# A change to a kernel

A Trainium2 kernel in Tile. Each change is traced through the code before it is run; then its result is given, and at the end why.

## The inputs

From the reference program:

~~~python
D_MODEL = 1024
BATCH = 1
SEQ = 256
DEPTH = 2
HEAD_DIM = 64
A_HEADS = 6
A_KV_HEADS = 2
B_HEADS = 6
C_HEADS = 4
C_KV_HEADS = 2
MIX_WIDTH = HEAD_DIM * (A_HEADS + B_HEADS + C_HEADS)
PROJ_WIDTHS = (A_HEADS * HEAD_DIM, A_KV_HEADS * HEAD_DIM, A_KV_HEADS * HEAD_DIM,
               B_HEADS * HEAD_DIM, B_HEADS * HEAD_DIM, B_HEADS * HEAD_DIM,
               C_HEADS * HEAD_DIM, C_KV_HEADS * HEAD_DIM, C_KV_HEADS * HEAD_DIM)
PROJ_WIDTH = sum(PROJ_WIDTHS)
ROPE_THETA = 10000.0
GRID_W = 64
Q_BLOCK = 128
DILATED_PATTERNS = ((128, 1), (512, 4), (2048, 16))
LOCAL_HALF_WINDOW = 128
LOCAL_BLOCK = 128
PEER_HEADS = 8
N_KEYS = 128
N_EXPERTS = N_KEYS * N_KEYS
PEER_TOPK = 16
PEER_DK = 128
PEER_CHUNK = 128
NORM_EPS = 1e-6
NEG_INF = -1e30
ATTN_SCALE = HEAD_DIM ** -0.5
kernel_name = "hybrid_parallel_heads_peer_encoder"
_drawn_inputs = setup_inputs
def setup_inputs(seed: int = 0) -> dict:
    key = jax.random.key(seed)
    ks = jax.random.split(key, 12)
    f32 = jnp.float32
    nrm = lambda k, shape: jax.random.normal(k, shape, dtype=f32)
    return {
        "x": nrm(ks[0], (BATCH, SEQ, D_MODEL)),
        "attn_norm": 1.0 + 0.02 * nrm(ks[1], (DEPTH, D_MODEL)),
        "w_in": nrm(ks[2], (DEPTH, D_MODEL, PROJ_WIDTH)) * D_MODEL ** -0.5,
        "qk_gain": 1.0 + 0.02 * nrm(ks[3], (DEPTH, 3, 2, HEAD_DIM)),
        "sink_logits": 0.5 * nrm(ks[4], (DEPTH, C_HEADS)),
        "out_norm": 1.0 + 0.02 * nrm(ks[5], (DEPTH, MIX_WIDTH)),
        "w_out": nrm(ks[6], (DEPTH, MIX_WIDTH, D_MODEL)) * MIX_WIDTH ** -0.5,
        "ffn_norm": 1.0 + 0.02 * nrm(ks[7], (DEPTH, D_MODEL)),
        "peer_wq": nrm(ks[8], (DEPTH, D_MODEL, PEER_HEADS * PEER_DK)) * D_MODEL ** -0.5,
        "peer_keys": nrm(ks[9], (DEPTH, PEER_HEADS, 2, N_KEYS, PEER_DK // 2)) * (PEER_DK // 2) ** -0.5,
        "peer_u": nrm(ks[10], (DEPTH, N_EXPERTS, D_MODEL)) * D_MODEL ** -0.5,
        "peer_v": nrm(ks[11], (DEPTH, N_EXPERTS, D_MODEL)) * PEER_HEADS ** -0.5,
    }
def setup_inputs(seed=0):
    import zlib
    import numpy as np
    out = dict(_drawn_inputs(seed))
    spreads = {}
    factors = {'sink_logits': 8.0}
    for name, (base, spread) in spreads.items():
        noise = np.random.default_rng([zlib.crc32(name.encode()), seed]).standard_normal(out[name].shape)
        drawn = base * np.exp(spread * noise) if base else spread * noise
        out[name] = __import__('jax').numpy.asarray(drawn.astype(out[name].dtype))
    for name, factor in factors.items():
        out[name] = (out[name] * factor).astype(out[name].dtype)
    return out
~~~

## The kernel

This version passes the check below. Parts that the changes do not touch are left out, as marked.

~~~python
import math
from contextlib import ExitStack
import concourse.bass as bass
import concourse.tile as tile
from concourse import mybir
from concourse._compat import with_exitstack
F32 = mybir.dt.float32
I32 = mybir.dt.int32
BF = mybir.dt.bfloat16
U32 = mybir.dt.uint32
AF = mybir.ActivationFunctionType
OP = mybir.AluOpType
# ... lines 13 to 18 stand in the diff
C_ID = 0
C_IO = 128
C_BB = 144
C_BC = 656
# ... lines 23 to 41 stand in the diff
    CON = cp.tile([128, C_END - C_BB], F32, name="CON")
    CI = cp.tile([128, C_BB], F32, name="CI")
    ident = CI[:, C_ID:C_ID + 128]
    iota = CI[:, C_IO:C_IO + 16]
    biasB = CON[:, 0:512].rearrange("p (b k) -> p b k", b=2)
    biasC = CON[:, 512:1024].rearrange("p (b k) -> p b k", b=2)
    tab = CON[:, 1024:1536].rearrange("p (b t d) -> p b t d", b=2, t=4)
# ... lines 49 to 56 stand in the diff
    FG = cp.tile([128, 1024], F32, name="FG")
    GA = cp.tile([128, 24], F32, name="GA")
    SK = cp.tile([128, 4], F32, name="SK")
# ... lines 60 to 88 stand in the diff
            nc.sync.dma_start(GA, gains[l])
        g = QG[l] = big(f"qkg{l}")
        nc.sync.dma_start(g[:, :768], qkg[l].partition_broadcast(128))
    def load_late(l):
        nc.sync.dma_start(KEYS, keys[l])
        nc.sync.dma_start(SK, sinks[l].partition_broadcast(128))
        nc.sync.dma_start(FG, ffn_gain[l].partition_broadcast(128))
    def rope_tables(l):
        gv = QG[l][:, :768].rearrange("p (w s d) -> p w s d", w=2, s=6)
        for b in range(2):
            for m in range(3):
                for w in range(2):
                    t = 2 * (m > 0) + w
                    nc.vector.tensor_tensor(
                        out=RT[:, b, w, 2 * m:2 * m + 2, :], in0=gv[:, w, 2 * m:2 * m + 2, :],
                        in1=tab[:, b, t:t + 1, :].to_broadcast([128, 2, 64]), op=OP.mult)
                    nc.vector.tensor_scalar(RT[:, b, w, 2 * m, :], RT[:, b, w, 2 * m, :],
                                            0.125, None, OP.mult)
    def rsqrt(a, n, name, tag="rs_r"):
        t = sp.tile([128, n], I32, tag="rs_i", name=f"{name}_i")
        w = sp.tile([128, n], F32, tag="rs_w", name=f"{name}_w")
        h = sp.tile([128, n], F32, tag="rs_h", name=f"{name}_h")
        r = sp.tile([128, n], F32, tag=tag, name=f"{name}_r")
        nc.vector.tensor_scalar(t, a.bitcast(I32), 1, None, OP.logical_shift_right)
        nc.vector.tensor_scalar(h, a, -0.5, None, OP.mult)
        nc.vector.tensor_scalar(t, t, -1.0, float(0x5F3759DF), OP.mult, OP.add)
        src = t.bitcast(F32)
        for _ in range(3):
# ... lines 117 to 122 left out
            src = r
        return r
    def rms_of(src, name, tag="rs_r"):
        sq = big(f"{name}_sq")
        ss = sp.tile([128, 2], F32, tag="ss", name=f"{name}_ss")
        for z in range(2):
            nc.scalar.activation(sq[:, z * 512:(z + 1) * 512], src[:, z * 512:(z + 1) * 512], AF.Square,
                                 scale=1.0 / 32, accum_out=ss[:, z:z + 1])
        nc.vector.tensor_scalar(ss[:, 0:1], ss[:, 0:1], ss[:, 1:2], EPS, OP.add, OP.add)
        return rsqrt(ss[:, 0:1], 1, name, tag)
    def transposes(src, n, dst_evac, name):
        for j0 in range(0, n, 4):
            m = min(4, n - j0)
            p = ps(f"{name}_{j0}")
            for j in range(m):
                nc.tensor.transpose(p[:, j * 128:(j + 1) * 128],
                                    src[:, (j0 + j) * 128:(j0 + j + 1) * 128], ident)
            dst_evac(j0, m, p[:, :m * 128].rearrange("p (j t) -> p j t", t=128))
    HT = {}
    RH = {}
    def norm_h(l, b):
        h = big(f"hT{l}{b}")
        HT[l, b] = h.rearrange("p (k t) -> p k t", k=8)
        def ev(j0, m, p):
            nc.vector.tensor_tensor(out=HT[l, b][:, j0:j0 + m, :], in0=p,
                                    in1=GA[:, j0:j0 + m].unsqueeze(2).to_broadcast([128, m, 128]),
                                    op=OP.mult)
        transposes(X[:, b, :], 8, ev, f"hTp{l}{b}")
        RH[l, b] = rms_of(X[:, b, :], f"h{l}{b}", f"rh{b}")
    def qk_rope(raw, h0, nh, groups, b, name):
        cs = slice(h0 * 64, (h0 + nh) * 64)
        rawv = raw[:, cs].rearrange("p (h d) -> p h d", d=64)
        t1 = big(f"{name}_t1")
        t2 = big(f"{name}_t2")
        a1 = t1[:, :nh * 64].rearrange("p (h d) -> p h d", d=64)
# ... lines 158 to 168 stand in the diff
            q = 2 if s < 2 else 1
            e = 32 // q
            for c in range(q):
                for z in range(2):
                    o = c * 32 + z * e
                    i = c * 32 + (1 - z) * e
# ... lines 175 to 211 stand in the diff
    def keys_t(l, b, j0, j1):
        p = ps(f"kT{l}{b}{j0}")[:, :(j1 - j0) * 128]
        for j in range(j0, j1):
            nc.tensor.transpose(p[:, (j - j0) * 128:(j - j0 + 1) * 128],
                                KRAW[l, b][:, j * 128:(j + 1) * 128], ident)
        nc.scalar.activation(KT[:, j0:j1, b * 128:(b + 1) * 128], p.rearrange("p (j t) -> p j t", t=128), AF.Copy)
    QRAW = {}
    def proj_q(l, b):
        raw = QRAW[l, b] = big(f"qraw{l}{b}")
# ... lines 221 to 237 stand in the diff
        transposes(raw, 8, ev, f"qT{l}{b}")
        yield
    def pair_info(p):
        if p < 3:
            return 0, [(p + 3 * s, s) for s in range(2)]
        if p < 6:
            return 1, [(2 * (p - 3) + s, 2 + 2 * (p - 3) + s) for s in range(2)]
        return 2, [(p - 6 + 2 * s, 8 + s) for s in range(2)]
    KTILE = [0, 0, 0, 1, 2, 3, 4, 4]
# ... lines 247 to 258 stand in the diff
        def scores(g):
            SC[g] = [ps(f"sc{l}{b}{g}{s}") for s in range(2)]
            for i in range(2):
                pr = 2 * g + i
                for s in range(2):
                    nc.tensor.matmul(SC[g][s][:, i * 256:(i + 1) * 256], QT[s * 64:(s + 1) * 64, pr, :],
                                     KT[s * 64:(s + 1) * 64, KTILE[pr], :], start=True, stop=True)
        def softmax(g):
            P = PR[g] = big(f"P{l}{b}{g}").rearrange("p (j k) -> p j k", j=4)
            m = sp.tile([128, 4], F32, tag="am", name=f"m{l}{b}{g}")
            nm = sp.tile([128, 4], F32, tag="anm", name=f"nm{l}{b}{g}")
            ls = sp.tile([128, 4], F32, tag="als", name=f"l{l}{b}{g}")
            src = {}
            for i in range(2):
                kind, _ = pair_info(2 * g + i)
                for s in range(2):
                    j = 2 * i + s
                    sv = SC[g][s][:, i * 256:(i + 1) * 256]
                    if kind == 0:
                        nc.vector.tensor_reduce(out=m[:, j:j + 1], in_=sv, axis=AX.X, op=OP.max)
                        src[j] = sv
                    else:
                        bias = (biasB if kind == 1 else biasC)[:, b, :]
                        nc.vector.tensor_tensor_reduce(out=P[:, j, :], in0=sv, in1=bias, scale=1.0,
                                                       scalar=NEG, op0=OP.add, op1=OP.max,
                                                       accum_out=m[:, j:j + 1])
# ... lines 285 to 288 left out
            for j in range(4):
                nc.scalar.activation(P[:, j, :], src[j], AF.Exp, bias=nm[:, j:j + 1], scale=1.0,
                                     accum_out=ls[:, j:j + 1])
# ... lines 292 to 297 left out
        def divide(g):
            P = PR[g]
# ... lines 300 to 305 left out
        def values(g):
            P = PR[g]
# ... lines 308 to 314 left out
        def pv(g):
# ... lines 316 to 321 left out
            for pair in zip(lo, hi):
                for t in range(2):
                    for o, mt, vh, j in pair:
                        nc.tensor.matmul(mix[mt // 4][o * 64:o * 64 + 64, mt % 4, :], V[:, t, vh * 64:(vh + 1) * 64],
                                         PTT[g][:, t, j, :], start=(t == 0), stop=(t == 1),
                                         skip_group_check=True)
        RM = {}
        def leave(g):
            m0, m1 = GROUPS[g]
            for a, e in ((m0, min(m1, 4)), (max(m0, 4), m1)):
                if a >= e:
                    continue
                src = mix[a // 4][:, a % 4:a % 4 + e - a, :]
                nc.vector.tensor_tensor(out=mT[:, a:e, :], in0=src,
                                        in1=GA[:, 8 + a:8 + e].unsqueeze(2).to_broadcast([128, e - a, 128]),
                                        op=OP.mult)
                nc.scalar.activation(sq[:, a:e, :], src, AF.Square)
        def project(g):
            m0, m1 = GROUPS[g]
            if idle and g == 0:
                pw = pa.tile([128, 1024], F32, tag="hm", name=f"wo{l}{b}{g}")
                pz = [pw[:, 0:512], pw[:, 512:1024]]
            else:
                pz = [ps(f"wo{l}{b}{g}{z}") for z in range(2)]
            def norm():
                t = ps(f"mss{l}{b}{g}")
                for m in range(m0, m1):
                    nc.tensor.matmul(t[:, 0:1], sq[:, m, :], ones, start=(m == m0), stop=(m == m1 - 1))
                ss = sp.tile([128, 1], F32, tag="mss", name=f"mssb{l}{b}{g}")
                nc.vector.tensor_scalar(ss, t[:, 0:1], 1.0 / (128 * (m1 - m0)), EPS, OP.mult, OP.add)
                return rsqrt(ss, 1, f"mr{l}{b}{g}")
            if g == 2:
# ... lines 354 to 360 stand in the diff
                yield
            for z in range(2):
                xs = X[:, b, z * 512:(z + 1) * 512]
                nc.vector.scalar_tensor_tensor(out=xs, in0=pz[z], scalar=r[:, 0:1], in1=xs,
# ... lines 365 to 376 stand in the diff
        if idle:
# ... lines 378 to 407 stand in the diff
        yield from project(2)
        h2t = big(f"h2T{l}{b}").rearrange("p (k t) -> p k t", k=8)
        H2T[l, b] = h2t
        def ev(j0, m, p):
            nc.vector.tensor_tensor(out=h2t[:, j0:j0 + m, :], in0=p,
                                    in1=GA[:, 16 + j0:16 + j0 + m].unsqueeze(2).to_broadcast([128, m, 128]),
                                    op=OP.mult)
        transposes(X[:, b, :], 8, ev, f"h2Tp{l}{b}")
        yield
        RF[l, b] = rms_of(X[:, b, :], f"f{l}{b}", f"rf{b}")
        yield
    def mixer_in(l, b):
        H2[l, b] = pa.tile([128, 1024], F32, tag="hm", name=f"h2p{l}{b}")
        for z in range(2):
# ... lines 422 to 431 stand in the diff
        yield
        for val, idx, src, scr in lists:
            nc.vector.match_replace(out=scr, in_to_replace=val[:, 0:8], in_values=src, imm_value=NEG)
        yield
        for val, idx, src, scr in lists:
            nc.vector.max(out=val[:, 8:16], in_=scr)
        yield
        for val, idx, src, scr in lists:
            nc.vector.max_index(out=idx[:, 0:8], in_max=val[:, 0:8], in_values=src)
        yield
        for val, idx, src, scr in lists:
            nc.vector.max_index(out=idx[:, 8:16], in_max=val[:, 8:16], in_values=scr)
        yield
    def route(l, b, h0, n):
        nm = f"{l}{b}{h0}"
        pq = ps(f"rq{nm}")
# ... lines 448 to 458 stand in the diff
            for p in range(2):
                nc.tensor.matmul(pk[p][:, hh * 128:(hh + 1) * 128], q2[p * 64:(p + 1) * 64, hh * 128:(hh + 1) * 128],
                                 KEYS[p * 64:(p + 1) * 64, h0 + hh, :], start=True, stop=True)
        for p in range(2):
            nc.scalar.activation(sS[:, p, :n * 128], pk[p][:, :n * 128], AF.Copy, scale=RF[l, b][:, 0:1])
        yield
        val = sp.tile([128, 2, 2, 16], F32, tag="rval", name=f"rv{nm}")[:, :, :n]
        idx = sp.tile([128, 2, 2, 16], U32, tag="ridx", name=f"ri{nm}")[:, :, :n]
        scr = sp.tile([128, 2, 128], F32, tag="rscr", name=f"rscr{nm}", bufs=1)
        pos = sp.tile([128, 2, 16], U32, tag="rpos", name=f"rpos{nm}")[:, :n]
        FX = {}
        for hh in range(n):
            yield from top16(*[(val[:, p, hh, :], idx[:, p, hh, :], sS[:, p, hh * 128:(hh + 1) * 128], scr[:, p, :])
                               for p in range(2)])
            FX[hh] = sp.tile([128, 2, 16, 16], BF, tag="fx", name=f"fx{nm}{hh}")
            for p in range(2):
                nc.scalar.activation(FX[hh][:, p], idx[:, p, hh, :].unsqueeze(2).to_broadcast([128, 16, 16]),
                                     AF.Copy, scale=128.0 if p == 0 else 1.0)
            c = sp.tile([128, 112], F32, tag="rc", name=f"rc{nm}{hh}")
            nc.vector.tensor_tensor(out=c[:, :64].rearrange("p (a b) -> p a b", a=4),
                                    in0=val[:, 0, hh, 0:4].unsqueeze(2).to_broadcast([128, 4, 16]),
                                    in1=val[:, 1, hh, :].unsqueeze(1).to_broadcast([128, 4, 16]), op=OP.add)
            nc.vector.tensor_tensor(out=c[:, 64:].rearrange("p (a b) -> p a b", a=12),
                                    in0=val[:, 0, hh, 4:16].unsqueeze(2).to_broadcast([128, 12, 4]),
# ... lines 483 to 490 left out
        nc.vector.tensor_scalar(ib, pos, 48.0, -48.0, OP.max, OP.add)
        nc.vector.tensor_scalar(ib, ib, 2, None, OP.logical_shift_right)
        yield
        nc.vector.tensor_tensor(out=aw, in0=ia, in1=ib, op=OP.max)
        nc.vector.tensor_copy(ab[:, 0], aw)
        t1 = sp.tile([128, 2, 16], F32, tag="rt1", name=f"rt1{nm}")[:, :n]
        nc.vector.tensor_scalar(t1, aw, 4.0, 48.0, OP.mult, OP.add)
        nc.vector.scalar_tensor_tensor(out=t1, in0=aw, scalar=16.0, in1=t1, op0=OP.mult, op1=OP.min)
        nc.vector.tensor_tensor(out=ab[:, 1], in0=pos, in1=t1, op=OP.subtract)
        yield
        cs = slice(16 * h0, 16 * (h0 + n))
        for hh in range(n):
            eq = sp.tile([128, 2, 16, 16], BF, tag="eq", name=f"eq{nm}{hh}", bufs=1)
            nc.vector.tensor_tensor(out=eq, in0=ab[:, :, hh, :].unsqueeze(2).to_broadcast([128, 2, 16, 16]),
                                    in1=iox.unsqueeze(1).to_broadcast([128, 2, 16, 16]), op=OP.is_equal)
            yield
            nc.vector.tensor_tensor(out=eq, in0=eq, in1=FX[hh], op=OP.mult)
            yield
            nc.vector.tensor_reduce(out=EF[l, b][:, 16 * (h0 + hh):16 * (h0 + hh) + 16],
                                    in_=eq.rearrange("p w x k -> p k (w x)"), axis=AX.X, op=OP.add)
            yield
        ei = sp.tile([128, 32], I32, tag="ei", name=f"ei{nm}", bufs=4)
        nc.vector.tensor_copy(ei[:, :16 * n], EF[l, b][:, cs])
        for hh in range(n):
# ... lines 515 to 569 stand in the diff
            for g in list(gens):
                if next(g, 0) == 0:
                    gens.remove(g)
    def chain(*gens):
        for g in gens:
            for _ in g:
                yield 1
    def once(f, *a):
        f(*a)
        yield 1
    def steps(gen, n):
        for _ in range(n):
            if next(gen, 0) == 0:
                return
    def rest(gen):
        for _ in gen:
            pass
    HEADS = ((0, 1), (1, 1), (2, 2), (4, 2), (6, 2))
# ... lines 588 to 683 stand in the diff
    con = np.zeros((128, C_END), np.float32)
    con[:, C_ID:C_ID + 128] = np.eye(128, dtype=np.float32)
    con[:, C_IO:C_IO + 16] = np.arange(16)
    k = np.arange(256)
    bB = np.zeros((128, 2, 256), np.float32)
    bC = np.zeros((128, 2, 256), np.float32)
    tab = np.zeros((128, 2, 4, 64), np.float32)
    e = np.arange(64)
    f64 = (10000.0 ** (-np.arange(0, 64, 2) / 64.0)).astype(np.float32)
    f32 = (10000.0 ** (-np.arange(0, 32, 2) / 32.0)).astype(np.float32)
    for b in range(2):
        q = (p + 128 * b)[:, None]
        d = np.abs(q - k[None, :])
        cnt = np.zeros((128, 256))
        for w, r in ((128, 1), (512, 4), (2048, 16)):
            half = w // (2 * r)
            cnt += (d % r == 0) & (d // r <= half)
        bB[:, b] = np.where(cnt > 0, np.log(np.maximum(cnt, 1)), -1e30)
        bC[:, b] = np.where(d <= 128, 0.0, -1e30)
        pos = (p + 128 * b).astype(np.float32)[:, None]
        row, col = np.floor(pos / 64), pos % 64
        angA = np.where(e[None, :] < 32, row, col).astype(np.float32) * f32[e % 16][None, :]
        ang1 = pos * f64[e % 32][None, :]
        sgA = np.where(e % 32 < 16, -1.0, 1.0)
        sg1 = np.where(e < 32, -1.0, 1.0)
        tab[:, b, 0] = np.cos(angA.astype(np.float64))
        tab[:, b, 1] = np.sin(angA.astype(np.float64)) * sgA
        tab[:, b, 2] = np.cos(ang1.astype(np.float64))
        tab[:, b, 3] = np.sin(ang1.astype(np.float64)) * sg1
    con[:, C_BB:C_BB + 512] = bB.reshape(128, 512)
    con[:, C_BC:C_BC + 512] = bC.reshape(128, 512)
    con[:, C_TAB:C_TAB + 512] = tab.reshape(128, 512)
    return con
def kernel(x, attn_norm, w_in, qk_gain, sink_logits, out_norm, w_out, ffn_norm, peer_wq, peer_keys,
           peer_u, peer_v):
    import numpy as np
    import concourse.bacc as _bacc
    from concourse.bass_utils import run_bass_kernel_spmd as _run
    A = [np.asarray(t) for t in (x, attn_norm, w_in, qk_gain, sink_logits, out_norm, w_out, ffn_norm,
                                 peer_wq, peer_keys, peer_u, peer_v)]
    x, attn_norm, w_in, qk_gain, sink_logits, out_norm, w_out, ffn_norm, peer_wq, peer_keys, peer_u, peer_v = A
    L = w_in.shape[0]
    b = np.cumsum([0, 384, 128, 128, 384, 384, 384, 256, 128, 128])
    qa, ka, va, qb, kb, vb, qc, kc, vc = [w_in[:, :, b[i]:b[i + 1]] for i in range(9)]
# ... lines 728 to 735 stand in the diff
                            ffn_norm.reshape(L, 8, 128).transpose(0, 2, 1)], axis=2)
    e = np.arange(64)
    swA, sw1 = e ^ 16, e ^ 32
    g = qk_gain.reshape(L, 6, 64)
# ... lines 740 to 750 stand in the diff
        feeds[f"in_{name}_dram"] = a
        args.append(nc.dram_tensor(f"in_{name}_dram", a.shape, mybir.dt.from_np(a.dtype), kind="ExternalInput").ap())
    args.append(nc.dram_tensor("out_0_dram", (256, 1024), F32, kind="ExternalOutput").ap())
    with tile.TileContext(nc) as tc:
        tile_trunk(tc, *args)
    r = _run(nc, [feeds], core_ids=[0])
    return r.results[0]["out_0_dram"].reshape(1, 256, 1024)
~~~

## The check

Each version is built for the chip and then run in the instruction-level simulator with its race detector on. The run must end, and the outputs must be finite and agree with the reference within bounds. A version can fail by a data race, a semaphore race, a deadlock, NaN or inf, wrong values, a read of memory that it has not written, or a refusal by the build. The simulator fills memory that was never written with NaN and refuses most reads of bytes that still belong to an earlier tile. Tile gives a tile its slot at its first write; tiles of one tag take their slots in the order in which the code first writes them, while other ready work may be reordered; a deadlock over slots is found when the kernel is built.

## Change 1, to the kernel above

~~~diff
--- before.py
+++ after.py
@@ -13,6 +13,8 @@
 AX = mybir.AxisListType
 PSUM = bass.MemoryType.PSUM
 NEG = -3.0e38
+N8 = 15
+N4 = 9
 EPS = 1e-6
 NKV = 1280
 NK = 640
@@ -23,19 +25,23 @@
 C_TAB = 1168
 C_END = 1680
 @with_exitstack
-def tile_trunk(ctx: ExitStack, tc: tile.TileContext, x, wkv, wq_in, w_out, wq, keys, u0, u1, v0, v1,
+def tile_trunk(ctx: ExitStack, tc: tile.TileContext, x, wkv, wq_in, w_out, wq, keys, uv0, uv1,
                cons, qkg, sinks, gains, ffn_gain, out):
     nc = tc.nc
     L = wkv.shape[0]
     ctx.enter_context(tc.manual_schedule())
     cp = ctx.enter_context(tc.tile_pool(name="cp", bufs=1))
-    wp = ctx.enter_context(tc.tile_pool(name="wp", bufs=8))
-    t4 = ctx.enter_context(tc.tile_pool(name="t4", bufs=18))
+    wp = ctx.enter_context(tc.tile_pool(name="wp", bufs=N8))
+    t4 = ctx.enter_context(tc.tile_pool(name="t4", bufs=N4))
     sp = ctx.enter_context(tc.tile_pool(name="sp", bufs=2))
     pp = ctx.enter_context(tc.tile_pool(name="pp", bufs=4, space=PSUM))
     pa = ctx.enter_context(tc.tile_pool(name="pa", bufs=1, space=PSUM))
     def big(name):
         return t4.tile([128, 1024], F32, tag="t4", name=name)
+    def slab(name):
+        return wp.tile([128, 2048], F32, tag="w8", name=name)
+    def bank(tag, name):
+        return pa.tile([128, 512], F32, tag=tag, name=name)
     def ps(name):
         return pp.tile([128, 512], F32, tag="ps", name=name)
     X = cp.tile([128, 2, 1024], F32, name="X")
@@ -49,8 +55,6 @@
     iox = cp.tile([128, 16, 16], BF, name="iox")
     ones = cp.tile([128, 1], F32, name="ones")
     nc.vector.memset(ones, 1.0)
-    Z = cp.tile([128, 4, 4, 64], F32, name="Z")
-    nc.gpsimd.memset(Z, 0.0)
     KT = cp.tile([128, 5, 256], F32, name="KT")
     V = cp.tile([128, 2, NK], F32, name="V")
     KEYS = cp.tile([128, 8, 128], F32, name="KEYS")
@@ -60,29 +64,22 @@
     RT = cp.tile([128, 2, 2, 6, 64], F32, name="RT")
     QT = cp.tile([128, 8, 128], F32, name="QT")
     WKV, WQI, WO, WQ = {}, {}, {}, {}
-    def load_kv(l, ks=range(8)):
-        WKV.setdefault(l, [])
-        for k in ks:
-            t = wp.tile([128, NKV], F32, tag="wkv", name=f"wkv{l}_{k}")
-            nc.sync.dma_start(t, wkv[l, k * 128:(k + 1) * 128, :])
-            WKV[l].append(t)
-    def load_wq(l):
-        WQ[l] = []
-        for k in range(8):
-            t = big(f"wqr{l}_{k}")
-            nc.sync.dma_start(t, wq[l, k * 128:(k + 1) * 128, :])
-            WQ[l].append(t)
-    def keep_wq(l):
-        for k in range(8):
-            t = wp.tile([128, 1024], F32, tag="wq", name=f"wq{l}_{k}")
-            nc.scalar.activation(t, WQ[l][k], AF.Copy)
-            WQ[l][k] = t
-    def load_k(l, src, dst, tag, name):
-        dst[l] = []
-        for k in range(8):
-            t = wp.tile([128, NKV if tag == "wkv" else 1024], F32, tag=tag, name=f"{name}{l}_{k}")
-            nc.sync.dma_start(t[:, :1024], src[l, k * 128:(k + 1) * 128, :])
-            dst[l].append(t)
+    def load(src, dst, l, name, tiles):
+        for i in tiles:
+            t = slab(f"{name}{l}_{i}")
+            nc.sync.dma_start(t, src[l, i])
+            dst.setdefault(l, []).append(t)
+    def w_kv(l, k, c0, n):
+        if n == 256:
+            return WKV[l][2].rearrange("p (k c) -> p k c", k=8)[:, k, :]
+        i = (0 if c0 == 0 else 3) + k // 4
+        return WKV[l][i].rearrange("p (k c) -> p k c", k=4)[:, k % 4, :]
+    def w_qi(l, k, c):
+        return WQI[l][2 * c + k // 4].rearrange("p (k c) -> p k c", k=4)[:, k % 4, :]
+    def w_o(l, m, z):
+        return WO[l][m // 2].rearrange("p (m c) -> p m c", m=2)[:, m % 2, z * 512:(z + 1) * 512]
+    def w_q(l, k, h):
+        return WQ[l][h // 2].rearrange("p (k c) -> p k c", k=8)[:, k, (h % 2) * 128:(h % 2) * 128 + 128]
     QG = {}
     def load_small(l):
         if l:
@@ -158,11 +155,15 @@
         a2 = t2[:, :nh * 64].rearrange("p (h d) -> p h d", d=64)
         nc.scalar.activation(t1[:, :nh * 64], raw[:, cs], AF.Square, scale=0.125)
         ss = sp.tile([128, nh], F32, tag="qss", name=f"{name}_ss")
+        yield
         nc.vector.tensor_reduce(out=ss, in_=a1, axis=AX.X, op=OP.add)
         nc.vector.tensor_scalar(ss, ss, EPS, None, OP.add)
+        yield
         r = rsqrt(ss, nh, f"{name}_r")
+        yield
         nc.vector.tensor_tensor(out=rawv, in0=rawv, in1=r.unsqueeze(2).to_broadcast([128, nh, 64]),
                                 op=OP.mult)
+        yield
         for f, n, s in groups:
             nc.vector.tensor_tensor(out=a1[:, f:f + n, :], in0=rawv[:, f:f + n, :],
                                     in1=RT[:, b, 0, s:s + 1, :].to_broadcast([128, n, 64]), op=OP.mult)
@@ -175,37 +176,28 @@
                     nc.vector.tensor_tensor(out=a2[:, f:f + n, o:o + e], in0=rawv[:, f:f + n, i:i + e],
                                             in1=RT[:, b, 1, s:s + 1, o:o + e].to_broadcast([128, n, e]),
                                             op=OP.mult)
+            yield
         nc.vector.tensor_tensor(out=rawv, in0=a1, in1=a2, op=OP.add)
     KRAW = {}
     KCH = ((0, 512), (512, 256), (768, 512))
-    def proj_kv(l, b, early=False):
+    def proj_kv(l, b):
         raw = KRAW[l, b] = big(f"kraw{l}{b}")
-        r = RH[l, b][:, 0:1]
-        P = {}
-        if early:
-            for c0, n in KCH:
-                P[c0] = ps(f"pkv{l}{b}{c0}")
+        for c0, n in KCH:
+            p = ps(f"pkv{l}{b}{c0}")
             for k in range(8):
-                for c0, n in KCH:
-                    nc.tensor.matmul(P[c0][:, :n], HT[l, b][:, k, :], WKV[l][k][:, c0:c0 + n],
-                                     start=(k == 0), stop=(k == 7))
-                yield
-        for c0, n in KCH:
-            if not early:
-                P[c0] = ps(f"pkv{l}{b}{c0}")
-                for k in range(8):
-                    nc.tensor.matmul(P[c0][:, :n], HT[l, b][:, k, :], WKV[l][k][:, c0:c0 + n],
-                                     start=(k == 0), stop=(k == 7))
-                    if k % 2 == 1:
-                        yield
-            p = P[c0]
+                nc.tensor.matmul(p[:, :n], HT[l, b][:, k, :], w_kv(l, k, c0, n), start=(k == 0), stop=(k == 7))
+                if k % 2 == 1:
+                    yield
+            r = RH[l, b][:, 0:1]
             if c0 == 0:
                 nc.scalar.activation(raw[:, :512], p, AF.Copy, scale=r)
-                qk_rope(raw, 0, 8, ((0, 2, 1), (2, 6, 3)), b, f"kr{l}{b}")
+                yield
+                yield from qk_rope(raw, 0, 8, ((0, 2, 1), (2, 6, 3)), b, f"kr{l}{b}")
             elif c0 == 512:
                 nc.scalar.activation(raw[:, 512:640], p[:, :128], AF.Copy, scale=r)
                 nc.scalar.activation(V[:, b, :128], p[:, 128:256], AF.Copy, scale=r)
-                qk_rope(raw, 8, 2, ((0, 2, 5),), b, f"ks{l}{b}")
+                yield
+                yield from qk_rope(raw, 8, 2, ((0, 2, 5),), b, f"ks{l}{b}")
             else:
                 nc.scalar.activation(V[:, b, 128:], p, AF.Copy, scale=r)
             yield
@@ -221,17 +213,14 @@
         for c in range(2):
             p = ps(f"pq{l}{b}{c}")
             for k in range(8):
-                nc.tensor.matmul(p, HT[l, b][:, k, :], WQI[l][k][:, c * 512:(c + 1) * 512],
+                nc.tensor.matmul(p, HT[l, b][:, k, :], w_qi(l, k, c),
                                  start=(k == 0), stop=(k == 7))
                 if k == 7:
                     nc.scalar.activation(raw[:, c * 512:(c + 1) * 512], p, AF.Copy, scale=RH[l, b][:, 0:1])
                 yield
-    def warm(p, n):
-        for _ in range(n):
-            nc.tensor.matmul(p[:, :512], ident, CON[:, :512], start=True, stop=True)
     def rope_q(l, b):
         raw = QRAW[l, b]
-        qk_rope(raw, 0, 16, ((0, 6, 0), (6, 6, 2), (12, 4, 4)), b, f"qr{l}{b}")
+        yield from qk_rope(raw, 0, 16, ((0, 6, 0), (6, 6, 2), (12, 4, 4)), b, f"qr{l}{b}")
         yield
         def ev(j0, m, p):
             nc.scalar.activation(QT[:, j0:j0 + m, :], p, AF.Copy)
@@ -247,12 +236,10 @@
     H2, H2T = {}, {}
     GROUPS = ((0, 3), (3, 6), (6, 8))
     RF = {}
-    def attn(l, b, idle=False):
-        if idle:
-            mix = [pa.tile([128, 4, 128], F32, tag=f"acc{z}", name=f"mix{l}{b}{z}") for z in range(2)]
-        else:
-            mx = pa.tile([128, 8, 128], F32, tag="hm", name=f"mix{l}{b}")
-            mix = [mx[:, 0:4], mx[:, 4:8]]
+    def attn(l, b, filler=None):
+        idle = filler is not None
+        mix = [(bank(f"acc{z}", f"mix{l}{b}{z}") if idle else ps(f"mix{l}{b}{z}")).rearrange("p (m q) -> p m q", m=4)
+               for z in range(2)]
         mT = big(f"mT{l}{b}").rearrange("p (m q) -> p m q", m=8)
         sq = big(f"msq{l}{b}").rearrange("p (m q) -> p m q", m=8)
         SC, PR, PTT, SM = {}, {}, {}, {}
@@ -354,7 +341,7 @@
                 r = norm()
             for z in range(2):
                 for m in range(m0, m1):
-                    nc.tensor.matmul(pz[z], mT[:, m, :], WO[l][m][:, z * 512:(z + 1) * 512],
+                    nc.tensor.matmul(pz[z], mT[:, m, :], w_o(l, m, z),
                                      start=(m == m0), stop=(m == m1 - 1))
                 if g < 2 and z == 0:
                     r = norm()
@@ -365,12 +352,15 @@
                                                op0=OP.mult, op1=OP.add)
         def wait(n):
             if idle:
-                warm(pa.tile([128, 1024], F32, tag="hm", name="warm"), n)
+                steps(filler, n)
         scores(0)
+        yield
         softmax(0)
         yield
         scores(1)
+        yield
         softmax(1)
+        yield
         divide(0)
         wait(4)
         yield
@@ -378,30 +368,35 @@
             keys_t(l, 1, 4, 5)
         values(0)
         scores(2)
+        yield
         divide(1)
         softmax(2)
         yield
         pv(0)
         values(1)
         scores(3)
+        yield
         divide(2)
         softmax(3)
         yield
         pv(1)
         wait(1)
         values(2)
+        yield
         leave(0)
         divide(3)
         yield
         yield from project(0)
         pv(2)
         values(3)
+        yield
         leave(1)
         yield
         p1 = project(1)
         next(p1)
         yield
         pv(3)
+        yield
         leave(2)
         yield
         yield from p1
@@ -422,10 +417,11 @@
             hs = slice(z * 512, (z + 1) * 512)
             nc.vector.scalar_tensor_tensor(out=H2[l, b][:, hs], in0=X[:, b, hs], scalar=RF[l, b][:, 0:1],
                                            in1=FG[:, hs], op0=OP.mult, op1=OP.mult)
-    BEST, EF, EI, DOT, DONE = {}, {}, {}, {}, {}
+    BEST, EF, EI, DOT, DONE, GATE, ACT = {}, {}, {}, {}, {}, {}, {}
     def route_alloc(l, b):
-        BEST[l, b] = sp.tile([128, 8, 16], F32, tag="best", name=f"best{l}{b}", bufs=1)
+        BEST[l, b] = sp.tile([128, 8, 16], F32, tag="best", name=f"best{l}{b}")
         EF[l, b] = sp.tile([128, 128], F32, tag="ef", name=f"ef{l}{b}", bufs=1)
+        GATE[l, b] = sp.tile([128, 8, 16], F32, tag="gate", name=f"gate{l}{b}")
     def top16(*lists):
         for val, idx, src, scr in lists:
             nc.vector.max(out=val[:, 0:8], in_=src)
@@ -448,11 +444,12 @@
         for hh in range(n):
             h = h0 + hh
             for k in range(8):
-                nc.tensor.matmul(pq[:, hh * 128:(hh + 1) * 128], WQ[l][k][:, h * 128:(h + 1) * 128],
+                nc.tensor.matmul(pq[:, hh * 128:(hh + 1) * 128], w_q(l, k, h),
                                  H2T[l, b][:, k, :], start=(k == 0), stop=(k == 7))
             yield
         q2 = sp.tile([128, 256], F32, tag="q2", name=f"q2{nm}", bufs=1)
         nc.scalar.activation(q2[:, :n * 128], pq[:, :n * 128], AF.Copy)
+        yield
         sS = sp.tile([128, 2, 256], F32, tag="sS", name=f"sS{nm}", bufs=1)
         pk = [ps(f"rs{nm}{p}") for p in range(2)]
         for hh in range(n):
@@ -515,55 +512,51 @@
             EI[l, b, h0 + hh] = ei[:, 16 * hh:16 * hh + 16]
         DONE.setdefault((l, b), set()).update(range(h0, h0 + n))
         yield
-    GATE, IDT = {}, {}
-    def gates(l, b):
-        g = sp.tile([128, 8, 16], F32, tag="gate", name=f"gate{l}{b}", bufs=1)
-        s = sp.tile([128, 8], F32, tag="gs", name=f"gs{l}{b}")
-        nc.vector.tensor_tensor(out=g, in0=BEST[l, b], in1=BEST[l, b][:, :, 0:1].to_broadcast([128, 8, 16]),
-                                op=OP.subtract)
+        g = GATE[l, b][:, h0:h0 + n, :]
+        best = BEST[l, b][:, h0:h0 + n, :]
+        s = sp.tile([128, 2], F32, tag="gs", name=f"gs{nm}")[:, :n]
+        nc.vector.tensor_tensor(out=g, in0=best, in1=best[:, :, 0:1].to_broadcast([128, n, 16]), op=OP.subtract)
         nc.scalar.activation(g, g, AF.Exp)
+        yield
         nc.vector.tensor_reduce(out=s, in_=g, axis=AX.X, op=OP.add)
         nc.vector.reciprocal(s, s)
-        nc.vector.tensor_tensor(out=g, in0=g, in1=s.unsqueeze(2).to_broadcast([128, 8, 16]), op=OP.mult)
-        GATE[l, b] = g
-        p = ps(f"idt{l}{b}")
-        nc.tensor.transpose(p[:, :128], EF[l, b], ident)
-        IDT[l, b] = sp.tile([128, 128], I32, tag="idt", name=f"idt{l}{b}")
-        nc.vector.tensor_copy(IDT[l, b], p[:, :128])
-    def u_slot(l, b, s):
-        t = t4.tile([128, 1024], F32, tag="t4", name=f"u{l}{b}{s}")
-        nc.gpsimd.indirect_dma_start(out=t, out_offset=None, in_=u_rows[l],
+        nc.vector.tensor_tensor(out=g, in0=g, in1=s.unsqueeze(2).to_broadcast([128, n, 16]), op=OP.mult)
+        GATED.setdefault((l, b), set()).update(range(h0, h0 + n))
+        yield
+    GATED = {}
+    ROW, ACC = {}, {}
+    def fetch(l, b, s):
+        t = ROW[l, b, s] = slab(f"uv{l}{b}{s}")
+        nc.gpsimd.indirect_dma_start(out=t, out_offset=None, in_=uv_rows[l],
                                      in_offset=bass.IndirectOffsetOnAxis(ap=EI[l, b, s // 16][:, s % 16:s % 16 + 1], axis=0))
-        nc.vector.scalar_tensor_tensor(out=t, in0=t, scalar=1.0, in1=H2[l, b], op0=OP.mult, op1=OP.mult,
-                                       accum_out=DOT[l, b][:, s:s + 1])
-    ACTT = {}
-    def acts(l, b):
-        a = sp.tile([128, 128], F32, tag="act", name=f"act{l}{b}", bufs=1)
-        nc.scalar.activation(a, DOT[l, b], AF.Gelu)
-        nc.vector.tensor_tensor(out=a, in0=a, in1=GATE[l, b].rearrange("p h k -> p (h k)"), op=OP.mult)
-        p = ps(f"actT{l}{b}")
-        nc.tensor.transpose(p[:, :128], a, ident)
-        ACTT[l, b] = sp.tile([128, 4, 32], F32, tag="actT", name=f"aT{l}{b}", bufs=1)
-        nc.vector.tensor_copy(ACTT[l, b], p[:, :128].rearrange("p (g t) -> p g t", g=4))
-    def z_cols(l, b, tt):
-        nc.scalar.activation(Z[:, tt % 4, :, 31:32], ACTT[l, b][:, :, tt:tt + 1], AF.Copy)
-    def v_group(l, b, tt, acc):
-        rows = []
-        for g in range(4):
-            t = t4.tile([128, 1024], F32, tag="t4", name=f"v{l}{b}{tt}_{g}")
-            c = g * 32 + tt
-            nc.gpsimd.indirect_dma_start(out=t, out_offset=None, in_=v_rows[l],
-                                         in_offset=bass.IndirectOffsetOnAxis(ap=IDT[l, b][:, c:c + 1], axis=0))
-            rows.append(t)
-        z = Z[:, tt % 4]
-        for h in range(2):
-            for g in range(4):
-                nc.tensor.matmul(acc[h][32 * g:32 * g + 32, :], z[:, g, 31 - tt:63 - tt],
-                                 rows[g][:, h * 512:(h + 1) * 512], start=(tt == 0), stop=(tt == 31),
-                                 skip_group_check=True, tile_position=(0, 32 * g))
-        if tt + 4 < 32:
-            z_cols(l, b, tt + 4)
-    u_rows, v_rows = (u0, u1), (v0, v1)
+        nc.vector.scalar_tensor_tensor(out=t[:, :1024], in0=t[:, :1024], scalar=1.0, in1=H2[l, b], op0=OP.mult,
+                                       op1=OP.mult, accum_out=DOT[l, b][:, s:s + 1])
+    DG = {}
+    def weigh(l, b, s):
+        a = ACT[l, b]
+        nc.scalar.activation(a[:, s:s + 2], DOT[l, b][:, s:s + 2], AF.Gelu)
+        gate = GATE[l, b].rearrange("p h k -> p (h k)")
+        for i in range(s, s + 2):
+            nc.scalar.activation(a[:, i:i + 1], a[:, i:i + 1], AF.Copy, scale=gate[:, i:i + 1])
+        for i in range(s, s + 2):
+            d = DG[l, b, i] = sp.tile([128, 128], F32, tag="dg", name=f"dg{l}{b}{i}", bufs=6)
+            nc.scalar.activation(d, ident, AF.Copy, scale=a[:, i:i + 1])
+    def gather_up(l, b, s):
+        for i in range(s, s + 2):
+            for h in range(2):
+                nc.tensor.matmul(ACC[l, b][h], DG[l, b, i], ROW[l, b, i][:, 1024 + h * 512:1536 + h * 512],
+                                 start=(i == 0), stop=(i == 127), skip_group_check=True)
+    def settle(l, b):
+        for z in range(2):
+            xs = X[:, b, z * 512:(z + 1) * 512]
+            nc.vector.tensor_tensor(out=xs, in0=xs, in1=ACC[l, b][z], op=OP.add)
+            if l == L - 1:
+                nc.sync.dma_start(out[b * 128:(b + 1) * 128, z * 512:(z + 1) * 512], xs)
+    def open_block(l, b):
+        DOT[l, b] = sp.tile([128, 128], F32, tag="dot", name=f"dot{l}{b}")
+        ACT[l, b] = sp.tile([128, 128], F32, tag="act", name=f"act{l}{b}")
+        mixer_in(l, b)
+    uv_rows = (uv0, uv1)
     def run(*gens):
         gens = list(gens)
         while gens:
@@ -588,96 +581,82 @@
     nc.sync.dma_start(X[:, 0, :], x[0:128, :])
     nc.sync.dma_start(CI, cons[:, :C_BB])
     nc.sync.dma_start(GA, gains[0])
-    load_kv(0, range(0, 2))
+    load(wkv, WKV, 0, "wkv", (0, 1))
     nc.sync.dma_start(X[:, 1, :], x[128:256, :])
-    load_kv(0, range(2, 4))
+    load(wkv, WKV, 0, "wkv", (2,))
     nc.sync.dma_start(CON[:, 1024:], cons[:, C_TAB:])
     load_small(0)
-    load_kv(0, range(4, 8))
-    load_k(0, wq_in, WQI, "wq", "wqi")
+    load(wkv, WKV, 0, "wkv", (3, 4))
+    load(wq_in, WQI, 0, "wqi", range(4))
     nc.sync.dma_start(CON[:, :1024], cons[:, C_BB:C_TAB])
     load_late(0)
     nc.vector.tensor_copy(iox, iota.unsqueeze(2).to_broadcast([128, 16, 16]))
     norm_h(0, 0)
-    kv = proj_kv(0, 0, True)
-    steps(kv, 3)
+    kv = proj_kv(0, 0)
+    steps(kv, 4)
     norm_h(0, 1)
-    steps(kv, 3)
     rope_tables(0)
-    rest(chain(kv, proj_q(0, 0)))
+    run(kv)
+    rest(proj_q(0, 0))
     rp = rope_q(0, 0)
-    steps(rp, 1)
     keys_t(0, 0, 0, 4)
     keys_t(0, 0, 4, 5)
     for l in range(L):
         if l:
             norm_h(l, 1)
-        rest(proj_kv(l, 1))
+        load(w_out, WO, l, "wo", range(4))
+        kv = proj_kv(l, 1)
         if l == 0:
-            rest(rp)
+            run(kv, rp)
+        else:
+            rest(kv)
+        load(wq, WQ, l, "wq", range(4))
         keys_t(l, 1, 0, 4)
-        load_k(l, w_out, WO, "wkv", "wo")
-        load_wq(l)
-        rest(attn(l, 0, True))
         pq1 = proj_q(l, 1)
+        rest(attn(l, 0, pq1))
+        route_alloc(l, 0)
+        rq = chain(*[route(l, 0, *h) for h in HEADS])
+        def routed(h, b):
+            while len(GATED.get((l, b), ())) < min(h + 1, 8):
+                steps(rq, 1)
+        while 0 not in DONE.get((l, 0), ()):
+            steps(rq, 1)
+            steps(pq1, 1)
+        rest(pq1)
+        open_block(l, 0)
+        bg = chain(rope_q(l, 1), attn(l, 1))
         for b in range(2):
-            DOT[l, b] = sp.tile([128, 128], F32, tag="dot", name=f"dot{l}{b}", bufs=1)
+            ACC[l, b] = [bank(f"acc{z}", f"acc{l}{b}{z}") for z in range(2)]
+            for s in range(128):
+                routed(min(s // 16 + 1, 7) if s % 16 else s // 16, b)
+                fetch(l, b, s)
+                if b == 1 and s == 1:
+                    settle(l, 0)
+                steps(rq, 2)
+                steps(bg, 1)
+                if s % 2:
+                    weigh(l, b, s - 1)
+                    if s > 1:
+                        gather_up(l, b, s - 3)
+                if b == 0 and s == 96:
+                    rest(bg)
+                    rest(rq)
+                    route_alloc(l, 1)
+                    rq = chain(*[route(l, 1, *h) for h in HEADS])
+                if b == 1 and s == 16 and l + 1 < L:
+                    load_small(l + 1)
+                    load(wkv, WKV, l + 1, "wkv", range(5))
+                    rope_tables(l + 1)
+                    bg = chain(once(norm_h, l + 1, 0), proj_kv(l + 1, 0), once(keys_t, l + 1, 0, 0, 4),
+                               once(keys_t, l + 1, 0, 4, 5), once(load, wq_in, WQI, l + 1, "wqi", range(4)),
+                               once(load_late, l + 1), proj_q(l + 1, 0), rope_q(l + 1, 0))
+                if b == 1 and s == 64:
+                    rest(rq)
+            gather_up(l, b, 126)
             if b == 0:
-                route_alloc(l, 0)
-                rq = chain(*[route(l, 0, *h) for h in HEADS], once(gates, l, 0))
-            def ensure(h):
-                while len(DONE.get((l, b), ())) < min(h + 1, 8):
-                    steps(rq, 1)
-            if b == 1:
-                mixer_in(l, 1)
-            for h in range(8):
-                if h == 0 and b == 0:
-                    ensure(0)
-                    mixer_in(l, 0)
-                ensure(h + 1)
-                for k in range(16):
-                    u_slot(l, b, 16 * h + k)
-                    steps(rq, 1 + (k % 2))
-                    if b == 0 and h == 0:
-                        steps(pq1, 1)
-                if b == 0 and h == 0:
-                    rest(pq1)
-                    keep_wq(l)
-            rest(rq)
-            acts(l, b)
-            acc = [pa.tile([128, 512], F32, tag=f"acc{z}", name=f"acc{l}{b}{z}") for z in range(2)]
-            if b == 0:
-                route_alloc(l, 1)
-                bg = chain(rope_q(l, 1), attn(l, 1))
-                rq = chain(*[route(l, 1, 2 * hp, 2) for hp in range(4)], once(gates, l, 1))
-                per = 1
-            elif l + 1 < L:
-                load_small(l + 1)
-                load_late(l + 1)
-                load_kv(l + 1)
-                load_k(l + 1, wq_in, WQI, "wq", "wqi")
-                rope_tables(l + 1)
-                bg = chain(once(norm_h, l + 1, 0), proj_kv(l + 1, 0), once(keys_t, l + 1, 0, 0, 4),
-                           once(keys_t, l + 1, 0, 4, 5), proj_q(l + 1, 0), rope_q(l + 1, 0))
-                per = 2
-            else:
-                bg = iter(())
-                per = 1
-            for tt in range(4):
-                z_cols(l, b, tt)
-            for tt in range(32):
-                v_group(l, b, tt, acc)
-                steps(bg, per)
-                if b == 1 and tt in (29, 30):
-                    warm(ps("warm"), 2)
-                if b == 0 and tt >= 25:
-                    steps(rq, 7)
-            rest(bg)
-            for z in range(2):
-                xs = X[:, b, z * 512:(z + 1) * 512]
-                nc.vector.tensor_tensor(out=xs, in0=xs, in1=acc[z], op=OP.add)
-                if l == L - 1:
-                    nc.sync.dma_start(out[b * 128:(b + 1) * 128, z * 512:(z + 1) * 512], xs)
+                open_block(l, 1)
+        rest(bg)
+        settle(l, 1)
 def _constants():
     import numpy as np
     p = np.arange(128)
@@ -728,8 +707,14 @@
     def heads(t, order):
         s = t.reshape(L, 1024, -1, 64)[:, :, order]
         return s.reshape(L, 1024, -1)
+    def slabs(t, w, n):
+        t = t.reshape(L, 8 // n, n, 128, -1, w)
+        return t.transpose(0, 4, 1, 3, 2, 5).reshape(L, -1, 128, 2048)
     wkv = np.concatenate([ka, kb, kc, va, vb, vc], axis=2)
-    wqi = np.concatenate([heads(qa, [0, 3, 1, 4, 2, 5]), qb, heads(qc, [0, 2, 1, 3])], axis=2)
+    wkv = np.concatenate([slabs(wkv[:, :, :512], 512, 4), slabs(wkv[:, :, 512:768], 256, 8),
+                          slabs(wkv[:, :, 768:], 512, 4)], axis=1)
+    wqi = slabs(np.concatenate([heads(qa, [0, 3, 1, 4, 2, 5]), qb, heads(qc, [0, 2, 1, 3])], axis=2), 512, 4)
+    uv = [np.concatenate([peer_u[l], peer_v[l]], axis=1) for l in range(2)]
     keys = peer_keys.transpose(0, 2, 4, 1, 3).reshape(L, 128, 8, 128)
     gains = np.concatenate([attn_norm.reshape(L, 8, 128).transpose(0, 2, 1),
                             out_norm.reshape(L, 8, 128).transpose(0, 2, 1),
@@ -740,11 +725,11 @@
     gs = np.concatenate([g[:, 0:2][:, :, swA], g[:, 2:][:, :, sw1]], axis=1)
     qkg = np.concatenate([g, gs], axis=1).reshape(L, 768)
     arrays = {
-        "x": x.reshape(256, 1024), "wkv": wkv, "wqi": wqi, "w_out": w_out, "wq": peer_wq, "keys": keys,
-        "u0": peer_u[0], "u1": peer_u[1], "v0": peer_v[0], "v1": peer_v[1], "cons": _constants(), "qkg": qkg, "sinks": sink_logits[:, [0, 2, 1, 3]],
+        "x": x.reshape(256, 1024), "wkv": wkv, "wqi": wqi, "w_out": slabs(w_out, 1024, 2),
+        "wq": slabs(peer_wq, 256, 8), "keys": keys, "uv0": uv[0], "uv1": uv[1], "cons": _constants(), "qkg": qkg, "sinks": sink_logits[:, [0, 2, 1, 3]],
         "gains": gains, "ffn_gain": ffn_norm,
     }
-    nc = _bacc.Bacc("TRN2", target_bir_lowering=False, num_devices=1)
+    nc = _bacc.Bacc("TRN2", target_bir_lowering=False, num_devices=1, dynamic_dma_scratch_size=4096)
     feeds, args = {}, []
     for name, a in arrays.items():
         a = np.ascontiguousarray(a)
~~~

### Trace

1. Hunks in order.
- Constants: N8=15, N4=9. Pool `wp` becomes tag "w8", 15 slots of [128,2048] F32. `t4` goes from 18 to 9 slots. Helpers `slab` and `bank` are new; `Z` is gone.
- Weight loads become `load`, with views `w_kv`, `w_qi`, `w_o`, `w_q`.
- `qk_rope` becomes a generator; `proj_kv` loses `early`; `warm` is removed.
- `attn` takes `filler`. Its non-idle `mix` moves from "hm" to two "ps" banks, and yields are added.
- `best` and `gate` get 2 buffers. Gates are computed per route group, `GATED` is new, IDT and ACTT go.
- `fetch`, `weigh`, `gather_up`, `settle` and `open_block` replace `u_slot` and `v_group`.
- The main loop is rewritten. Host arrays become slabs and uv rows; DMA scratch is 4096.

2. SBUF space, as a difference. Old: wkv 8×5120=40960, wq 8×4096=32768, t4 18×4096=73728, total 147456. New: 15×8192=122880 plus 9×4096=36864, total 159744, so +12288. `Z` gives −4096. In `sp`: best, gate, dot, act +512 each (+2048), dg 6×512=+3072, idt −1024, actT −512, so +3584. Net is +11776. The Trainium skill gives 16 KiB per partition as the descriptor scratch; 4096 frees 12288. The balance is −512 bytes, so it fits if the parameter sets that carveout. A gather needs 128 row descriptors, few beside 4096 B on 16 partitions.

3. PSUM space: pp 4 banks, "hm" 2, acc0 and acc1 1 each, 8 in all.

4. Slab layout. `slabs(t,w,n)` reshapes to (L, 8/n, n, 128, cols, w) and transposes to (L, cols, 8/n, 128, n, w). wkv columns 0:512 give tiles 0,1; 512:768 tile 2; 768: tiles 3,4. `w_kv` reads k//4, 2, 3+k//4, and loads append in order 0..4. wqi is 2c+k//4; w_out is m//2; wq is h//2 with half h%2. All match. The argument order follows the `arrays` dict.

5. "w8" slots. Startup: WKV 5 + WQI 4 + WO 4 = 13. `load(wq...)` stands after `proj_kv(l,1)` has run out, so WKV is free. Block 0: WO 4 + WQ 4 + rows. At odd s, `fetch(s)` comes before `gather_up(s-3)`, so rows s-3..s live: 4, total 12. Block 1, s=16: WO is free since `rest(bg)` at s=96; WQ 4 + WKV 5 + rows, at most 13.
Does WQI(l+1) arrive while WQ is still needed (17)? The bg chain takes one step per s from 17: norm 1, proj_kv 12+11+5=28, keys 2, so the load is step 32 at s=48. Route steps: about 22 for n=1 and 37 for n=2 (the left-out lines could shift this by a few). From s=97, 31×2=62 steps in block 0; the last group's WQ matmuls are near step 120, s about 29 of block 1. WQ is free by 48. `load_late` at s=49 overwrites KEYS after their last read near s=30, so it closes as well.

6. "t4" slots. Startup, `run(kv, rp)`: hT01, qraw00, kraw01 and four temporaries, 7. Idle attention: hT01, PTT2, P3, mT, msq, 5. Block 0 background: h2T, qraw or mT/msq/P/PTT, 6 or fewer. Next-layer work in block 1: about 7. Nine suffice.

7. "ps" slots, the narrowest place: `mix` in ps, scores held over new yields, and the router using the same four banks.
- `mix[0]` is first written in pv(0). Head 2,5 and B pairs keep pv(0), pv(1) on mt 0..3, so `mix[1]` is first written in pv(2).
- bg step j runs at s=j-1. rope_q takes 9 steps, attn starts at 10. Step 17 does pv(0), values(1), scores(3): mix0 + SC 2 = 3 held.
- Router: `routed` at s=1 finishes group 1, and `steps(rq, 2)` in the same s starts group 2. At s=17, h=2 needs three gated heads, so group 2 is finished there and `steps(rq,2)` begins group 3: its `pq` bank makes 4. bg step 18 is softmax(3), freeing SC. At s=18 the q2 copy frees `pq`, then `pk` takes 2: mix0+2=3.
- Group 3 needs no further ps. project(0) is step 21: mix0, pz0, t, then pz1 once t is read, 4 at most. Step 22 consumes pz before pv(2). Step 24: mix1, pz 2, t, 4 at most. Attention ends near s=31; group 4 asks for ps near s=35.
No fifth bank is demanded. The forced finish at s=17 makes this independent of a hidden yield or two.

8. Idle attention with `filler`: one projection bank is held open over `wait(4)` and `wait(1)`. scores(3): 1+2. project(1): pz0, t, pz1 plus the filler, 4 at most. "hm" serves only project(0) there, and `mixer_in` later.

9. acc and hm reuse. ACC[l,1] is first written by `gather_up(l,1,0)` at s=3; `settle(l,0)` at s=1 has read ACC[l,0]. H2[l,1] is written by `open_block(l,1)` after every dot product of block 0. mix(l+1,0) follows `settle(l,1)`.

10. Gather arithmetic. `weigh` makes DG[p,q]=ident·a[p], a diagonal, so the matmul adds a[t]·v[t]. start at i=0, stop at 127. s=127 gathers 124,125, and `gather_up(l,b,126)` ends it. dg: 4 live of 6. Rows are fully written by the 2048-wide gather; the dot overwrites only columns 0:1024 and the matmul reads 1024:2048. `scalar_tensor_tensor` has one PSUM tensor input, legal.

11. Read before write? GATE for head s//16: `routed` at s%16==0 asks for len ≥ s//16+1, and otherwise one head further. EI is set before GATED. `weigh(s-1)` reads DOT columns s-1 and s, both fetched. ei has 4 slots: block 0's fifth group comes near s=50, after head 0's fetches; block 1's near s=44, after its s=15. EF (1 slot) is reallocated after `rest(rq)`. DOT, ACT, GATE and BEST alternate over two slots.

12. Generators sharing `sp`: `run(kv, rp)` holds at most one `rs_r` and one `qss` each, so no more than 2 of 2. In the main loop only bg calls rsqrt. RT, GA and QT of the next layer are written after `rest(bg)` of attn(l,1). `next(g,0)==0` is False for a yielded None, so the loops advance.

13. Weighing: no fault was found. The riskiest new access is the pair of "ps" mix banks beside scores, pz and the router; it is closed by `routed(min(s // 16 + 1, 7) if s % 16 else s // 16, b)`, which puts group 3's banks at s=17..18, and by mix[1] starting only in pv(2). Left over are the tight SBUF sum and the left-out lines of `values` and `route`. The forecast is a pass.

Verdict before the run: it passes the check (chance of passing: 81 in 100).

### Result

The version passed the check. It also gave the right result on a Trainium2 chip.

## Why change 1 passed

A near version deadlocked:

~~~text
DeadlockException: Deadlock detected!
Tile sc0020_552 (needed by I-554, InstMatmult from kernel.py::256) is waiting for a slot of tag 'mx0' of pool 'pa' (bufs=1); all of that tag's slots are held by pq010_531.
If the tiles on a line above must be live at the same time, raise bufs= for their tag or give some of them another tag.
  line 746, in kernel: with tile.TileContext(nc) as tc:
~~~

From that version to this one:

~~~diff
--- before.py
+++ after.py
@@ -35,5 +35,5 @@
     t4 = ctx.enter_context(tc.tile_pool(name="t4", bufs=N4))
     sp = ctx.enter_context(tc.tile_pool(name="sp", bufs=2))
-    pp = ctx.enter_context(tc.tile_pool(name="pp", bufs=2, space=PSUM))
+    pp = ctx.enter_context(tc.tile_pool(name="pp", bufs=4, space=PSUM))
     pa = ctx.enter_context(tc.tile_pool(name="pa", bufs=1, space=PSUM))
     def big(name):
@@ -43,10 +43,5 @@
     def bank(tag, name):
         return pa.tile([128, 512], F32, tag=tag, name=name)
-    WIDE = [True, 0]
     def ps(name):
-        if WIDE[0]:
-            WIDE[1] = (WIDE[1] + 1) % 4
-            if WIDE[1] >= 2:
-                return bank(f"mx{WIDE[1] - 2}", name)
         return pp.tile([128, 512], F32, tag="ps", name=name)
     X = cp.tile([128, 2, 1024], F32, name="X")
@@ -244,5 +239,5 @@
     def attn(l, b, filler=None):
         idle = filler is not None
-        mix = [bank(f"acc{z}" if idle else f"mx{z}", f"mix{l}{b}{z}").rearrange("p (m q) -> p m q", m=4)
+        mix = [(bank(f"acc{z}", f"mix{l}{b}{z}") if idle else ps(f"mix{l}{b}{z}")).rearrange("p (m q) -> p m q", m=4)
                for z in range(2)]
         mT = big(f"mT{l}{b}").rearrange("p (m q) -> p m q", m=8)
@@ -629,5 +624,4 @@
             steps(pq1, 1)
         rest(pq1)
-        WIDE[0] = False
         open_block(l, 0)
         bg = chain(rope_q(l, 1), attn(l, 1))
@@ -648,5 +642,4 @@
                     rest(bg)
                     rest(rq)
-                    WIDE[0] = True
                     route_alloc(l, 1)
                     rq = chain(*[route(l, 1, *h) for h in HEADS])
~~~

The most exposed place is the idle attention. `steps(filler, n)` with n=4 issues only k=0..3 of the first `proj_q(l, 1)` bank. That bank, `pq010`, must stay live over `scores(2)` until its later matmuls and its evacuating copy.

What keeps this right is `pp` with `bufs=4` and one tag. `ps` returns `pp.tile(...)`, and any of the four slots freed first will serve. At `scores(2)` the demand is the open projection bank plus two score banks, with the banks of `values(0)` draining.

The near version rotated `ps` by `WIDE[1] = (WIDE[1] + 1) % 4`, and two of the four turns named single-slot tags, `mx0` and `mx1`. Its message says that `sc0020` waited for `mx0`, held by `pq010`. The matmuls that would finish `pq010` come later in the code: one more filler step at `wait(1)`, the rest after the idle attention, in the loop with `steps(pq1, 1)`. Since `tc.manual_schedule()` holds the matmuls to the written order, the scores in front of them could never get their bank, whatever other bank was free.

The rule is in the message: all slots of that tag are held. That both versions have the same number of banks comes from the code: 2+2 against 4. How many turns lay between the two tiles depends on the left-out lines of `values`.

The trace in hindsight. The forecast was right. Step 8 decided it: it counts the filler's open bank beside two score banks (`scores(3): 1+2`; `scores(2)`, where the near version stopped, has the same count) and at most 4 in `project(1)`. Step 7 calls another place the narrowest; the near run stopped in the idle attention instead. One part of step 7 is false: `project` yields once for each `z`, so the `pz` banks of `project(0)` are consumed in step 23, not 22, and `next(p1)` is step 25, where only `pz0` and `t` are written, not two `pz` banks. Its bound of four banks still holds. Recounted: SBUF +11776 and −12288 give −512; the `proj_kv` steps 12+11+5=28; the bank total 8. Step 5's and step 7's router timing, and step 6's tile counts, rest on left-out lines or estimates. The pass settles the doubt of step 2 over space and the bank and slot demands of steps 5 to 8 for this build.

To carry over. When a generator is paused with a PSUM accumulation open, count its bank among the live ones at every allocation made before it resumes. Count per tag: a rotation over single-slot tags can block on the held one while another bank is free.
